# A change to a kernel

A Trainium2 kernel in Tile for eight cores. Each change is traced through the code before it is run; then its result is given, and at the end why.

## The inputs

From the reference program:

~~~python
D_MODEL = 1024
BATCH = 1
SEQ = 2048
DEPTH = 1
D_MIX = 2 * D_MODEL
D_SSD = D_MIX // 2
SSD_HEAD_DIM = 64
SSD_HEADS = D_SSD // SSD_HEAD_DIM
SSD_GROUPS = 2
HEADS_PER_GROUP = SSD_HEADS // SSD_GROUPS
D_STATE = 128
SSD_CONV = 4
CHUNK = 128
D_XBC = D_SSD + 2 * SSD_GROUPS * D_STATE
D_CF = D_MIX - D_SSD
CF_KERNEL = 31
D_FF = 4 * D_MODEL
D_IN_PROJ = D_SSD + D_XBC + SSD_HEADS + 2 * D_CF
EPS = 1e-5
kernel_name = "hymba_style_ssd_conformer_hybrid"
_first_inputs = setup_float32
_narrow_inputs = setup_float32
~~~

The reference program's inputs, by name, type and shape, before any split over the cores:

~~~text
x: bfloat16 [1, 2048, 1024]
c: bfloat16 [1, 1024]
w_ada: bfloat16 [1, 1024, 6144]
b_ada: bfloat16 [1, 6144]
norm_mix_w: bfloat16 [1, 1024]
w_in: bfloat16 [1, 1024, 4624]
conv_ssd_w: bfloat16 [1, 4, 1536]
conv_ssd_b: bfloat16 [1, 1536]
dt_bias: bfloat16 [1, 16]
a_log: bfloat16 [1, 16]
d_skip: bfloat16 [1, 16]
ssd_norm_w: bfloat16 [1, 1024]
conv_cf_w: bfloat16 [1, 31, 1024]
conv_cf_b: bfloat16 [1, 1024]
cf_ln_w: bfloat16 [1, 1024]
cf_ln_b: bfloat16 [1, 1024]
w_out: bfloat16 [1, 2048, 1024]
norm_mlp_w: bfloat16 [1, 1024]
w_mlp1: bfloat16 [1, 1024, 4096]
w_mlp2: bfloat16 [1, 4096, 1024]
norm_final_w: bfloat16 [1024]
~~~

## The kernel

This version passes the check below. Parts that the changes do not touch are left out, as marked.

~~~python
import random
import concourse.bass as bass
import concourse.tile as tile
from concourse import mybir
F32 = mybir.dt.float32
BF = mybir.dt.bfloat16
AF = mybir.ActivationFunctionType
OP = mybir.AluOpType
AX = mybir.AxisListType
P = 128
D = 1024
KB = 8
T = 256
HALO = 32
TE = T + HALO
SEQ = 2048
DFF = 4096
NH = 16
EPS = 1e-5
GROUPS = [list(range(8))]
C_Z, C_XBC, C_DT, C_A, C_B, C_END = 0, 1024, 2560, 2576, 3600, 4624
def input_shard_spec():
    ax = ("core_a", "core_b", "hbm")
    return {
        "w_ada": (None, ax, None),
        "c": (None, ax),
    }
class Arena:
    def __init__(self, pool, limit):
        self.pool, self.limit, self.specs, self.off = pool, limit, {}, {}
    def want(self, name, shape, dtype, t0, t1, at=None):
        n = 1
        for s in shape[1:]:
            n *= s
        size = (n * mybir.dt.size(dtype) + 31) // 32 * 32
        self.specs[name] = (shape, dtype, t0, t1, size, at)
# ... lines 37 to 66 left out
    def __call__(self, name):
        shape, dtype, _, _, _, _ = self.specs[name]
        return self.pool.tile(list(shape), dtype, name=name, tag=name, offset=self.off[name])
def kernel(tc, ins, outs):
# ... lines 71 to 73 left out
    V, S, G, PE, SY = nc.vector, nc.scalar, nc.gpsimd, nc.tensor, nc.sync
    with (
        tc.tile_pool(name="big", bufs=1) as big,
# ... lines 77 to 79 left out
    ):
        pass
        A = Arena(big, 207 * 1024)
        W = A.want
# ... lines 84 to 92 left out
        for i in range(4, 8):
            W(f"w2_{i}", [P, 4, 1024], BF, 120, 159)
        W("identb", [P, P], BF, 0, 200)
        W("identf", [P, P], F32, 0, 200)
        W("onesb", [P, P], BF, 0, 200)
        W("params", [P, 108], F32, 0, 200)
        W("scw", [P, 48], F32, 0, 39)
        W("mod", [P, 48], F32, 0, 200)
        W("amix", [P, 8], F32, 0, 200)
        W("amlp", [P, 8], F32, 0, 200)
        W("gmix", [P, D], BF, 60, 130)
        W("gmlp", [P, D], BF, 60, 200)
        W("wf", [P, D], BF, 60, 200)
        W("xt", [P, 2, D], BF, 0, 130)
        W("x2", [P, 2, D], F32, 110, 200)
        W("mhalf", [P, T], F32, 0, 200)
        W("smallf", [P, 64], F32, 0, 200)
        W("halom", [P, 8], F32, 0, 39)
        W("dskip", [P, 8], F32, 0, 59)
        W("hd", [16, 4], F32, 0, 39)
        W("prow", [P, P], BF, 0, 5)
        W("prow2", [48, P], BF, 0, 5)
        W("ca", [P, 8], F32, 0, 5)
        W("cab", [P, 2], BF, 0, 30)
        W("wada0", [P, 2048], BF, 0, 8)
        W("wada1", [P, 4096], BF, 0, 35)
        W("mp0", [P, 16], F32, 0, 10)
        W("mp1", [P, 32], F32, 0, 39)
        W("ms0", [16, P], F32, 0, 10)
        W("ms1", [32, P], F32, 0, 39)
        W("mr0", [16, 8, P], F32, 0, 10)
        W("mr1", [32, 8, P], F32, 0, 59)
        W("xh", [HALO, D], BF, 0, 10)
        W("sqj", [P, D], BF, 0, 10)
        W("xs", [P, 2, D], BF, 0, 10)
        W("xsh", [HALO, D], BF, 0, 10)
        W("xsT", [P, KB, TE], BF, 0, 12)
        W("hT", [P, KB, TE], BF, 10, 69)
# ... lines 131 to 146 left out
        W("Dt", [P, NH], F32, 14, 59)
        W("dgx", [P, 48, P], BF, 0, 39)
        W("xbT", [P, 12, 260], BF, 15, 39)
        W("xbS", [P, 12, T], BF, 20, 100)
# ... lines 151 to 160 left out
        W("hin", [P, 8, P], BF, 25, 100)
        W("y1", [P, KB, T], BF, 36, 100)
        for i in range(2):
            W(f"th{i}", [P, TE], F32, 40, 69)
        W("uT", [P, KB, TE], BF, 40, 75)
        W("U4", [P, 32, 285], BF, 45, 90)
        W("cwr", [P, 2, 4, 32], BF, 0, 60)
        W("cw", [P, 256], F32, 40, 60)
        W("m32", [P, 32], BF, 0, 60)
        W("cfw", [P, 256, 32], BF, 40, 90)
        W("sz", [P, KB, T], BF, 60, 105)
        W("uu", [P, KB, 2, T], BF, 80, 110)
        W("mean", [P, T], F32, 85, 110)
        W("var", [P, T], F32, 85, 110)
        W("rstdu", [P, T], F32, 85, 110)
        W("ut", [P, KB, T], BF, 85, 110)
        W("uo", [P, KB, T], BF, 90, 119)
        W("yg", [P, KB, T], BF, 95, 112)
        W("ysq", [P, KB, T], BF, 95, 112)
        W("rstdy", [P, 2, T], F32, 95, 112)
        W("yo", [P, KB, T], BF, 95, 119)
        W("xs2", [P, 2, D], BF, 115, 135)
        W("sqj2", [P, D], BF, 115, 135)
# ... lines 184 to 192 left out
        def ps(pool, shape, dtype=F32):
            tag = {id(pmm): "mm", id(pr): "r", id(pt): "t"}[id(pool)]
            tp_n[0] += 1
            return pool.tile(list(shape), dtype, tag=tag, name=f"{tag}{tp_n[0]}")
        identf = A("identf")
        G.memset(identf[:], 0.0)
        G.affine_select(out=identf[:], in_=identf[:], compare_op=OP.not_equal, fill=1.0,
                        base=0, pattern=[[-1, P]], channel_multiplier=1)
        identb = A("identb")
        V.tensor_copy(identb[:], identf[:])
        smallf = A("smallf")
        halom = A("halom")
        G.memset(halom[:], 1.0)
        G.memset(halom[:, 0:1], 0.0)
        mhalf = A("mhalf")
        G.memset(mhalf[:], -0.5)
        onesb = A("onesb")
        G.memset(onesb[:], 1.0)
        onesr = A("onesr")
        G.memset(onesr[:], 1.0)
        selc = A("selc")
        G.memset(selc[:], 0.0)
        for base in (0, -32, -64):
            G.affine_select(out=selc[:], in_=selc[:], compare_op=OP.not_equal, fill=1.0,
                            base=base, pattern=[[-1, 16]], channel_multiplier=1)
        trim = A("trim")
        G.memset(trim[:], 1.0)
        G.affine_select(out=trim[:], in_=trim[:], compare_op=OP.is_ge, fill=0.0,
                        base=0, pattern=[[1, P]], channel_multiplier=-1)
        m32 = A("m32")
        G.memset(m32[:], 0.0)
        for base in (0, -32, -64, -96):
            G.affine_select(out=m32[:], in_=m32[:], compare_op=OP.not_equal, fill=0.5,
                            base=base, pattern=[[-1, 32]], channel_multiplier=1)
        pid_s = nc.sync.partition_id()
        ca = A("ca")
        cin = big.tile([P, 1], BF, name="cin", tag="cin", offset=A.off["sqj"])
        S.dma_start(out=cin[:], in_=ins["c"].rearrange("o k -> k o"), allow_slow_non_contiguous=True)
        wada0, wada1 = A("wada0"), A("wada1")
        S.dma_start(out=wada0[:], in_=ins["w_ada"][0, :, 0:2048])
        xt = A("xt")
        xh = A("xh")
        for t in range(2):
            SY.dma_start(out=xt[:, t, :], in_=x[0, bass.ds(pid_s * T + t * P, P), :])
        SY.dma_start(out=xh[:], in_=x[0, bass.ds((pid_s * T + (SEQ - HALO)) % SEQ, HALO), :])
        prow, prow2 = A("prow"), A("prow2")
        r0 = 0
        PO = {}
        for nm, cnt in (("b_ada", 48), ("norm_mix_w", 8), ("norm_mlp_w", 8), ("conv_ssd_b", 12),
                        ("ssd_norm_w", 8), ("conv_cf_b", 8), ("cf_ln_w", 8), ("cf_ln_b", 8)):
            S.dma_start(out=prow[r0:r0 + cnt, :], in_=ins[nm][0, :].rearrange("(b p) -> b p", p=P))
            PO[nm] = r0
            r0 += cnt
        S.dma_start(out=prow2[:], in_=ins["conv_ssd_w"][0].rearrange("k (b p) -> (k b) p", p=P))
        cwr = A("cwr")
        G.memset(cwr[:], 0.0)
        ccw = ins["conv_cf_w"][0]
        hd = A("hd")
        for j, nm in enumerate(("dt_bias", "a_log")):
            G.dma_start(out=hd[:, j:j + 1], in_=ins[nm][0, :].rearrange("(h o) -> h o", o=1),
                        allow_slow_non_contiguous=True)
        dskip = A("dskip")
        for hh in range(2):
            G.dma_start(
                out=dskip[hh * 64:(hh + 1) * 64, :],
                in_=ins["d_skip"][0, :].rearrange("(b h) -> h b", h=2)[hh:hh + 1, :].broadcast_to([64, 8]),
                allow_slow_non_contiguous=True)
        wxbc, wglu, wz = A("wxbc"), A("wglu"), A("wz")
        w3 = w_in[0].rearrange("(kb p) c -> p kb c", p=P)
        SY.dma_start(out=wxbc[:, :, 1536:1552], in_=w3[:, :, C_DT:C_A])
        SY.dma_start(out=wxbc[:, :, 0:768], in_=w3[:, :, C_XBC:C_XBC + 768])
        SY.dma_start(out=wxbc[:, :, 768:1536], in_=w3[:, :, C_XBC + 768:C_DT])
        S.dma_start(out=wada1[:], in_=ins["w_ada"][0, :, 2048:6144])
        for q in range(2):
            SY.dma_start(out=wglu[:, :, q * 512:(q + 1) * 512], in_=w3[:, :, C_A + q * 512:C_A + (q + 1) * 512])
            SY.dma_start(out=wglu[:, :, 1024 + q * 512:1024 + (q + 1) * 512],
                         in_=w3[:, :, C_B + q * 512:C_B + (q + 1) * 512])
        SY.dma_start(out=wz[:], in_=w3[:, :, 0:1024])
        wo = [A("wo0"), A("wo1")]
        wov = ins["w_out"][0].rearrange("(kb p) c -> p kb c", p=P)
        S.activation(out=ca[:, 0:1], in_=cin[:], func=AF.Exp, scale=-1.0)
        V.tensor_scalar(out=ca[:, 1:2], in0=ca[:, 0:1], scalar1=1.0, scalar2=None, op0=OP.add)
        V.reciprocal(ca[:, 2:3], ca[:, 1:2])
        cab = A("cab")
        V.tensor_tensor(out=cab[:, 0:1], in0=ca[:, 2:3], in1=cin[:], op=OP.mult)
        params = A("params")
        scw = A("scw")
        mod = A("mod")
        def mod_part(wt, nblk, mp, ms, mr, lo):
            pm = ps(pt, [P, nblk])
            for j in range(nblk):
                PE.matmul(pm[:, j:j + 1], lhsT=wt[:, j * P:(j + 1) * P], rhs=cab[:, 0:1], start=True, stop=True)
            V.tensor_copy(mp[:], pm[:])
            pm2 = ps(pt, [nblk, P])
            PE.transpose(pm2[:], mp[:], identf[:])
            V.tensor_copy(ms[:], pm2[:])
            with tc.collective(replica_groups=GROUPS, shared_outs=[mr[:]], sems=1) as cc:
                (recv,) = cc.sems
                inc = cc.remote_dma_broadcast_einops(mr[:], ms[:], remote_sem=recv, repeat="R p f -> S p R f")
                cc.wait_inc(recv, inc, acquire=[mr[:]])
            pm3 = ps(pt, [P, nblk])
            for r in range(8):
                PE.matmul(pm3[:], lhsT=mr[:, r, :], rhs=identf[0:nblk, 0:nblk], start=(r == 0), stop=(r == 7))
            V.tensor_tensor(out=mod[:, lo:lo + nblk], in0=pm3[:], in1=params[:, lo:lo + nblk], op=OP.add)
        mod_tiles0 = (A("mp0"), A("ms0"), A("mr0"))
        xs, xsh = A("xs"), A("xsh")
        sqj = A("sqj")
        ss = smallf
        for t in range(2):
            S.activation(out=sqj[:], in_=xt[:, t, :], func=AF.Square, accum_out=ss[:, t:t + 1])
        S.activation(out=sqj[0:HALO, :], in_=xh[:], func=AF.Square, accum_out=ss[0:HALO, 2:3])
        def rstd_cols(dst, src, n, p=P):
            V.tensor_scalar(out=dst, in0=src, scalar1=1.0 / D, scalar2=EPS, op0=OP.mult, op1=OP.add)
            G.tensor_tensor(out=dst, in0=dst, in1=mhalf[0:p, 0:n], op=OP.pow)
        rstd_cols(ss[:, 4:6], ss[:, 0:2], 2)
        rstd_cols(ss[0:HALO, 6:7], ss[0:HALO, 2:3], 1, HALO)
        for t in range(2):
            V.tensor_scalar(out=xs[:, t, :], in0=xt[:, t, :], scalar1=ss[:, 4 + t:5 + t], scalar2=None, op0=OP.mult)
        V.tensor_scalar(out=xsh[:], in0=xh[:], scalar1=ss[0:HALO, 6:7], scalar2=None, op0=OP.mult)
        pp = ps(pr, [P, 108], BF)
        PE.transpose(pp[:], prow[0:108, :], identb[0:108, 0:108])
        V.tensor_copy(params[:], pp[:])
        pp2 = ps(pr, [P, 48], BF)
        PE.transpose(pp2[:], prow2[:], identb[0:48, 0:48])
        V.tensor_copy(scw[:], pp2[:])
        mod_part(wada0, 16, *mod_tiles0, 0)
        xsT = A("xsT")
        for k in range(KB):
            px = ps(pmm, [P, TE], BF)
            PE.transpose(px[:, 0:HALO], xsh[:, k * P:(k + 1) * P], identb[0:HALO, 0:HALO])
            for t in range(2):
                PE.transpose(px[:, HALO + t * P:HALO + (t + 1) * P], xs[:, t, k * P:(k + 1) * P], identb[:])
            if k % 2:
                S.copy(xsT[:, k, :], px[:])
            else:
                V.tensor_copy(xsT[:, k, :], px[:])
        dgx = A("dgx")
        for i in range(48):
            G.tensor_scalar(out=dgx[:, i, :], in0=identb[:], scalar1=scw[:, i:i + 1], scalar2=None, op0=OP.mult)
        amix, amlp = A("amix"), A("amlp")
        V.scalar_tensor_tensor(out=amix[:], in0=mod[:, 8:16], scalar=1.0,
                               in1=params[:, PO["norm_mix_w"]:PO["norm_mix_w"] + 8], op0=OP.add, op1=OP.mult)
        hT = A("hT")
        for k in range(KB):
            V.tensor_scalar(out=hT[:, k, :], in0=xsT[:, k, :], scalar1=amix[:, k:k + 1], scalar2=mod[:, k:k + 1],
                            op0=OP.mult, op1=OP.add)
        pid_v = nc.vector.partition_id()
        V.tensor_scalar(out=hT[:, :, 0:HALO], in0=hT[:, :, 0:HALO], scalar1=halom[:, bass.ds(pid_v, 1)],
                        scalar2=None, op0=OP.mult)
        pdt = ps(pt, [16, T])
        for k in range(KB):
            PE.matmul(pdt[:], lhsT=wxbc[:, k, 1536:1552], rhs=hT[:, k, HALO:TE], start=(k == 0), stop=(k == KB - 1))
        dt1, dt2, dt3, dtv, la, acs, wst = (A(n) for n in ("dt1", "dt2", "dt3", "dtv", "la", "acs", "wst"))
        S.activation(out=hd[:, 2:3], in_=hd[:, 1:2], func=AF.Exp)
        S.activation(out=dt1[:], in_=pdt[:], func=AF.Abs, bias=hd[:, 0:1])
        S.activation(out=dt1[:], in_=dt1[:], func=AF.Exp, scale=-1.0)
        S.activation(out=dt2[:], in_=dt1[:], func=AF.Ln, bias=1.0)
        V.tensor_scalar(out=dt3[:], in0=pdt[:], scalar1=hd[:, 0:1], scalar2=0.0, op0=OP.add, op1=OP.max)
        V.tensor_tensor(out=dtv[:], in0=dt2[:], in1=dt3[:], op=OP.add)
        V.tensor_scalar(out=la[:], in0=dtv[:], scalar1=hd[:, 2:3], scalar2=-1.0, op0=OP.mult, op1=OP.mult)
        V.tensor_tensor_scan(out=acs[:], data0=onesr[:], data1=la[:], initial=0.0, op0=OP.mult, op1=OP.add)
        acs3, acsr = A("acs3"), A("acsr")
        G.memset(acs3[:], 0.0)
        V.tensor_copy(acs3[0:16, :], acs[:])
        V.tensor_tensor(out=acsr[:], in0=acs[:], in1=acs3[0:16, :], op=OP.subtract)
        V.tensor_copy(acs3[32:48, :], acsr[:])
        mid = big.tile([16, T], BF, name="midb", tag="midb", offset=A.off["dt1"])
        V.tensor_copy(mid[:], acsr[:])
        V.tensor_tensor(out=acs3[64:80, :], in0=acsr[:], in1=mid[:], op=OP.subtract)
        S.activation(out=wst[:], in_=acs[:], func=AF.Exp, scale=-1.0, bias=acs[:, T - 1:T])
        V.tensor_tensor(out=wst[:], in0=wst[:], in1=dtv[:], op=OP.mult)
        ptk = ps(pt, [P, 6, 16])
        for j, src in enumerate((acs, dtv, wst)):
            for t in range(2):
                PE.transpose(ptk[:, 2 * j + t, :], src[:, t * P:(t + 1) * P], identf[0:16, 0:16])
# ... lines 368 to 402 left out
        V.scalar_tensor_tensor(out=amlp[:], in0=mod[:, 32:40], scalar=1.0,
                               in1=params[:, PO["norm_mlp_w"]:PO["norm_mlp_w"] + 8], op0=OP.add, op1=OP.mult)
# ... lines 405 to 438 left out
        with tc.collective(replica_groups=GROUPS, shared_outs=[rcv[:]], sems=1) as cc:
            (recv,) = cc.sems
            inc = cc.remote_dma_broadcast_einops(rcv[:], pay[:], remote_sem=recv, rearrange="R p S f -> S p R f")
            cc.wait_inc(recv, inc, acquire=[rcv[:]])
        pre, hst, hin = A("pre"), A("hst"), A("hin")
        G.memset(pre[:, 0, :], 0.0)
# ... lines 445 to 447 left out
        for j in range(1, 7):
            for hh in range(2):
                cs = slice(hh * 64, hh * 64 + 64)
                V.scalar_tensor_tensor(out=hst[:, cs], in0=hst[:, cs], scalar=dec[:, j, hh:hh + 1],
                                       in1=rcv[:, j, cs], op0=OP.mult, op1=OP.add)
            V.tensor_copy(pre[:, j + 1, :], hst[:])
        with tc.collective(replica_groups=GROUPS, shared_outs=[hin[:]], sems=1) as cc:
            (recv,) = cc.sems
            inc = cc.remote_dma_broadcast_einops(hin[:], pre[:], remote_sem=recv, rearrange="R p S f -> S p R f")
            cc.wait_inc(recv, inc, acquire=[hin[:]])
        y1 = A("y1")
        for hp in range(8):
            g = hp // 4
            V.tensor_tensor(out=E[:, 2 * hp:2 * hp + 2, :], in0=E[:, 2 * hp:2 * hp + 2, :],
                            in1=cbm[:, g:g + 1, :].broadcast_to([P, 2, 384]), op=OP.mult)
            py = ps(pr, [P, T])
            for j in range(2):
                h = 2 * hp + j
                rows = slice(64 * j, 64 * j + 64)
                PE.matmul(py[rows, :], lhsT=xdt[:, 0, h * 64:(h + 1) * 64], rhs=E[:, h, 0:T],
                          start=True, stop=False)
                PE.matmul(py[rows, P:T], lhsT=xdt[:, 1, h * 64:(h + 1) * 64], rhs=E[:, h, T:384],
                          start=False, stop=True)
            V.scalar_tensor_tensor(out=y1[:, hp, :], in0=xbS[:, hp, :], scalar=dskip[:, hp:hp + 1],
                                   in1=py[:], op0=OP.mult, op1=OP.add)
            G.tensor_tensor(out=EA[:, 2 * hp:2 * hp + 2, :], in0=EA[:, 2 * hp:2 * hp + 2, :],
                            in1=xbS[:, 10 + g:11 + g, :].broadcast_to([P, 2, T]), op=OP.mult)
        cwv = ccw.rearrange("k (b q c) -> b q k c", b=8, q=4)
        for s in range(4):
            for h in range(2):
                for bb in range(4):
                    for q in range(4):
                        rr = bb * 32 + q * 8
                        g0 = 1 if s == 0 else 0
                        k0 = 4 * g0 + s - 1
                        (S if s % 2 else SY).dma_start(
                            out=cwr[rr + g0:rr + 8, h, s, :],
                            in_=cwv[h * 4 + bb, q, k0:31:4, :])
        uT = A("uT")
        ths = [A("th0"), A("th1")]
        U4 = A("U4")
        cw = A("cw")
        for h in range(2):
            pcw = ps(pt, [P, P], BF)
            PE.transpose(pcw[:], cwr[:, h, :, :].rearrange("p s c -> p (s c)"), identb[:])
            V.tensor_copy(cw[:, h * P:(h + 1) * P], pcw[:])
        cfw = A("cfw")
        for h in range(8):
            G.tensor_tensor(out=cfw[:, h * 32:(h + 1) * 32, :],
                            in0=m32[:].unsqueeze(1).broadcast_to([P, 32, 32]),
                            in1=cw[:, h * 32:(h + 1) * 32].unsqueeze(2).broadcast_to([P, 32, 32]), op=OP.mult)
        for i in range(8):
            pa = ps(pmm, [P, TE])
            pb = ps(pmm, [P, TE])
            for k in range(KB):
                PE.matmul(pb[:], lhsT=wglu[:, k, D + i * P:D + (i + 1) * P], rhs=hT[:, k, :],
                          start=(k == 0), stop=(k == KB - 1))
            for k in range(KB):
                PE.matmul(pa[:], lhsT=wglu[:, k, i * P:(i + 1) * P], rhs=hT[:, k, :],
                          start=(k == 0), stop=(k == KB - 1))
            th = ths[i % 2]
            S.activation(out=th[:], in_=pb[:], func=AF.Tanh, scale=0.5)
            V.scalar_tensor_tensor(out=uT[:, i, :], in0=th[:], scalar=1.0, in1=pa[:], op0=OP.add, op1=OP.mult)
            for s in range(4):
                n = 285 if s < 3 else 284
                for q in range(4):
                    (SY if q % 2 else S).dma_start(out=U4[32 * s:32 * s + 32, i * 4 + q, 0:n],
                                                   in_=uT[32 * q:32 * q + 32, i, s + 1:s + 1 + n])
        for i in range(2):
            SY.dma_start(out=wo[1 - i][:], in_=wov[:, 8 * (1 - i):8 * (1 - i) + 8, :])
        sz = A("sz")
        for i in range(8):
            pz = ps(pmm, [P, T])
            for k in range(KB):
                PE.matmul(pz[:], lhsT=wz[:, k, i * P:(i + 1) * P], rhs=hT[:, k, HALO:TE],
                          start=(k == 0), stop=(k == KB - 1))
            S.activation(out=sz[:, i, :], in_=pz[:], func=AF.Silu)
        gmix, gmlp, wf = A("gmix"), A("gmlp"), A("wf")
        S.dma_start(out=wf[:], in_=ins["norm_final_w"].rearrange("(o d) -> o d", o=1).broadcast_to([P, D]))
        for dst, col in ((gmix, 16), (gmlp, 40)):
            for half in range(2):
                pg = ps(pr, [P, 512])
                for b in range(4):
                    bb = half * 4 + b
                    PE.matmul(pg[:, b * P:(b + 1) * P],
                              lhsT=mod[:, col + bb:col + bb + 1].broadcast_to([P, P]), rhs=identf[:],
                              start=True, stop=True)
                V.tensor_copy(dst[:, half * 512:(half + 1) * 512], pg[:])
        uu = A("uu")
        ccb = PO["conv_cf_b"]
        for i in range(8):
            pc = ps(pmm, [P, T])
            for g in range(8):
                for q in range(4):
                    PE.matmul(pc[32 * q:32 * q + 32, :], lhsT=cfw[:, (i * 4 + q) * 8 + g, :],
                              rhs=U4[:, i * 4 + q, 4 * g:4 * g + T], start=(g == 0), stop=(g == 7))
            S.activation(out=uu[:, i, 0, :], in_=pc[:], func=AF.Identity, bias=params[:, ccb + i:ccb + i + 1])
            V.tensor_tensor(out=uu[:, i, 1, :], in0=uu[:, i, 0, :], in1=uu[:, i, 0, :], op=OP.mult)
        pst = ps(pt, [P, 2, T])
        for i in range(8):
            PE.matmul(pst[:], lhsT=onesb[:], rhs=uu[:, i, :, :], start=(i == 0), stop=(i == 7))
        mean, var, rstdu = A("mean"), A("var"), A("rstdu")
        V.tensor_scalar(out=mean[:], in0=pst[:, 0, :], scalar1=1.0 / D, scalar2=None, op0=OP.mult)
        V.tensor_tensor(out=rstdu[:], in0=mean[:], in1=mean[:], op=OP.mult)
        V.scalar_tensor_tensor(out=var[:], in0=pst[:, 1, :], scalar=1.0 / D, in1=rstdu[:],
                               op0=OP.mult, op1=OP.subtract)
        V.tensor_scalar(out=var[:], in0=var[:], scalar1=0.0, scalar2=EPS, op0=OP.max, op1=OP.add)
        G.tensor_tensor(out=rstdu[:], in0=var[:], in1=mhalf[:], op=OP.pow)
        ut, uo = A("ut"), A("uo")
        lw, lb = PO["cf_ln_w"], PO["cf_ln_b"]
        for i in range(8):
            V.tensor_tensor(out=ut[:, i, :], in0=uu[:, i, 0, :], in1=mean[:], op=OP.subtract)
            V.tensor_tensor(out=ut[:, i, :], in0=ut[:, i, :], in1=rstdu[:], op=OP.mult)
            S.activation(out=uo[:, i, :], in_=ut[:, i, :], func=AF.Silu, scale=params[:, lw + i:lw + i + 1],
                         bias=params[:, lb + i:lb + i + 1])
        x2 = A("x2")
        yg, ysq, rstdy, yo = A("yg"), A("ysq"), A("rstdy"), A("yo")
        acc = {}
        for t in range(2):
            for n in range(2):
                acc[t, n] = ps(pmm, [P, 512])
        for t in range(2):
            for kb in range(8):
                for n in range(2):
                    PE.matmul(acc[t, n][:], lhsT=uo[:, kb, t * P:(t + 1) * P],
                              rhs=wo[1][:, kb, n * 512:(n + 1) * 512], start=(kb == 0), stop=False)
        for hp in range(8):
            py = ps(pr, [P, T])
            for j in range(2):
                h = 2 * hp + j
                PE.matmul(py[64 * j:64 * j + 64, :], lhsT=hin[:, hp, 64 * j:64 * j + 64], rhs=EA[:, h, :],
                          start=True, stop=True)
            V.tensor_tensor(out=y1[:, hp, :], in0=y1[:, hp, :], in1=py[:], op=OP.add)
            G.tensor_tensor(out=yg[:, hp, :], in0=y1[:, hp, :], in1=sz[:, hp, :], op=OP.mult)
            V.tensor_tensor(out=ysq[:, hp, :], in0=yg[:, hp, :], in1=yg[:, hp, :], op=OP.mult)
        sn = PO["ssd_norm_w"]
        for g in range(2):
            pg = ps(pt, [P, T])
            for i in range(4):
                PE.matmul(pg[:], lhsT=onesb[:], rhs=ysq[:, 4 * g + i, :], start=(i == 0), stop=(i == 3))
            V.tensor_scalar(out=rstdy[:, g, :], in0=pg[:], scalar1=1.0 / 512, scalar2=EPS, op0=OP.mult, op1=OP.add)
            G.tensor_tensor(out=rstdy[:, g, :], in0=rstdy[:, g, :], in1=mhalf[:], op=OP.pow)
            for i in range(4 * g, 4 * g + 4):
                V.scalar_tensor_tensor(out=yo[:, i, :], in0=yg[:, i, :], scalar=params[:, sn + i:sn + i + 1],
                                       in1=rstdy[:, g, :], op0=OP.mult, op1=OP.mult)
        w1 = [A(f"w1_{i}") for i in range(8)]
        w1v = ins["w_mlp1"][0].rearrange("(kb p) c -> p kb c", p=P)
        for i in range(8):
            SY.dma_start(out=w1[i][:], in_=w1v[:, :, i * 512:(i + 1) * 512])
        xs2, sqj2, h2T = A("xs2"), A("sqj2"), A("h2T")
        for t in range(2):
            for kb in range(8):
                for n in range(2):
                    PE.matmul(acc[t, n][:], lhsT=yo[:, kb, t * P:(t + 1) * P],
                              rhs=wo[0][:, kb, n * 512:(n + 1) * 512], start=False, stop=(kb == 7))
            for n in range(2):
                cs = slice(n * 512, (n + 1) * 512)
                V.tensor_tensor(out=x2[:, t, cs], in0=acc[t, n][:], in1=gmix[:, cs], op=OP.mult)
                G.tensor_tensor(out=x2[:, t, cs], in0=x2[:, t, cs], in1=xt[:, t, cs], op=OP.add)
            S.activation(out=sqj2[:], in_=x2[:, t, :], func=AF.Square, accum_out=ss[:, 8 + t:9 + t])
            rstd_cols(ss[:, 10 + t:11 + t], ss[:, 8 + t:9 + t], 1)
            V.tensor_scalar(out=xs2[:, t, :], in0=x2[:, t, :], scalar1=ss[:, 10 + t:11 + t], scalar2=None, op0=OP.mult)
            pxt = ps(pt, [P, D], BF)
            for b in range(8):
                PE.transpose(pxt[:, b * P:(b + 1) * P], xs2[:, t, b * P:(b + 1) * P], identb[:])
            for b in range(8):
                if b % 2:
# ... lines 615 to 634 left out
        for t in range(2):
# ... lines 636 to 650 left out
            with tc.collective(replica_groups=GROUPS, shared_outs=[oall[t][:]], sems=1) as cc:
                (recv,) = cc.sems
                inc = cc.remote_dma_broadcast_einops(oall[t][:], ob[:, t, :], remote_sem=recv,
                                                     repeat="R p f -> S p R f")
                cc.wait_inc(recv, inc, acquire=[oall[t][:]])
            ov = out[0].rearrange("(r t p) d -> t p r d", t=2, p=P)
            for rr in range(2):
                SY.dma_start(out=ov[t, :, rr * 4:(rr + 1) * 4, :], in_=oall[t][:, rr * 4:(rr + 1) * 4, :])
~~~

## The check

Each version is built for the chip and then run in the instruction-level simulator with its race detector on. The run must end, and the outputs must be finite and agree with the reference within bounds. A version can fail by a data race, a semaphore race, a deadlock, NaN or inf, wrong values, a read of memory that it has not written, or a refusal by the build. The simulator fills memory that was never written with NaN and refuses most reads of bytes that still belong to an earlier tile. Tile gives a tile its slot at its first write; tiles of one tag take their slots in the order in which the code first writes them, while other ready work may be reordered; a deadlock over slots is found when the kernel is built.

## Change 1, to the kernel above

~~~diff
--- before.py
+++ after.py
@@ -105,7 +105,7 @@
         W("wf", [P, D], BF, 60, 200)
         W("xt", [P, 2, D], BF, 0, 130)
         W("x2", [P, 2, D], F32, 110, 200)
-        W("mhalf", [P, T], F32, 0, 200)
+        W("mhalf", [P, 8], F32, 0, 200)
         W("smallf", [P, 64], F32, 0, 200)
         W("halom", [P, 8], F32, 0, 39)
         W("dskip", [P, 8], F32, 0, 59)
@@ -119,9 +119,9 @@
         W("mp0", [P, 16], F32, 0, 10)
         W("mp1", [P, 32], F32, 0, 39)
         W("ms0", [16, P], F32, 0, 10)
-        W("ms1", [32, P], F32, 0, 39)
-        W("mr0", [16, 8, P], F32, 0, 10)
-        W("mr1", [32, 8, P], F32, 0, 59)
+        W("ms1", [16, 2, P], F32, 0, 39)
+        W("mr0", [P, P], F32, 0, 10)
+        W("mr1", [P, 2, P], F32, 0, 59)
         W("xh", [HALO, D], BF, 0, 10)
         W("sqj", [P, D], BF, 0, 10)
         W("xs", [P, 2, D], BF, 0, 10)
@@ -164,15 +164,18 @@
             W(f"th{i}", [P, TE], F32, 40, 69)
         W("uT", [P, KB, TE], BF, 40, 75)
         W("U4", [P, 32, 285], BF, 45, 90)
-        W("cwr", [P, 2, 4, 32], BF, 0, 60)
+        W("ccr", [32, D], BF, 0, 60)
+        W("sel16", [P, 16], F32, 0, 60)
+        W("gmb", [P, 48], BF, 0, 80)
         W("cw", [P, 256], F32, 40, 60)
         W("m32", [P, 32], BF, 0, 60)
         W("cfw", [P, 256, 32], BF, 40, 90)
         W("sz", [P, KB, T], BF, 60, 105)
         W("uu", [P, KB, 2, T], BF, 80, 110)
         W("mean", [P, T], F32, 85, 110)
-        W("var", [P, T], F32, 85, 110)
-        W("rstdu", [P, T], F32, 85, 110)
+        W("ucol", [P, 32], F32, 85, 110)
+        W("ycol", [P, 32], F32, 95, 112)
+        W("rstdu", [P, T], BF, 85, 110)
         W("ut", [P, KB, T], BF, 85, 110)
         W("uo", [P, KB, T], BF, 90, 119)
         W("yg", [P, KB, T], BF, 95, 112)
@@ -215,6 +218,8 @@
         for base in (0, -32, -64):
             G.affine_select(out=selc[:], in_=selc[:], compare_op=OP.not_equal, fill=1.0,
                             base=base, pattern=[[-1, 16]], channel_multiplier=1)
+        sel16 = A("sel16")
+        V.tensor_reduce(out=sel16[:], in_=identf[:].rearrange("p (r q) -> p q r", q=16), axis=AX.X, op=OP.add)
         trim = A("trim")
         G.memset(trim[:], 1.0)
         G.affine_select(out=trim[:], in_=trim[:], compare_op=OP.is_ge, fill=0.0,
@@ -227,9 +232,9 @@
         pid_s = nc.sync.partition_id()
         ca = A("ca")
         cin = big.tile([P, 1], BF, name="cin", tag="cin", offset=A.off["sqj"])
-        S.dma_start(out=cin[:], in_=ins["c"].rearrange("o k -> k o"), allow_slow_non_contiguous=True)
+        SY.dma_start(out=cin[:], in_=ins["c"].rearrange("o k -> k o"), allow_slow_non_contiguous=True)
         wada0, wada1 = A("wada0"), A("wada1")
-        S.dma_start(out=wada0[:], in_=ins["w_ada"][0, :, 0:2048])
+        SY.dma_start(out=wada0[:], in_=ins["w_ada"][0, :, 0:2048])
         xt = A("xt")
         xh = A("xh")
         for t in range(2):
@@ -238,19 +243,19 @@
         prow, prow2 = A("prow"), A("prow2")
         r0 = 0
         PO = {}
-        for nm, cnt in (("b_ada", 48), ("norm_mix_w", 8), ("norm_mlp_w", 8), ("conv_ssd_b", 12),
-                        ("ssd_norm_w", 8), ("conv_cf_b", 8), ("cf_ln_w", 8), ("cf_ln_b", 8)):
-            S.dma_start(out=prow[r0:r0 + cnt, :], in_=ins[nm][0, :].rearrange("(b p) -> b p", p=P))
+        for nm, cnt, eng in (("b_ada", 48, S), ("norm_mix_w", 8, S), ("norm_mlp_w", 8, G), ("conv_ssd_b", 12, G),
+                             ("ssd_norm_w", 8, G), ("conv_cf_b", 8, G), ("cf_ln_w", 8, G), ("cf_ln_b", 8, G)):
+            eng.dma_start(out=prow[r0:r0 + cnt, :], in_=ins[nm][0, :].rearrange("(b p) -> b p", p=P))
             PO[nm] = r0
             r0 += cnt
         S.dma_start(out=prow2[:], in_=ins["conv_ssd_w"][0].rearrange("k (b p) -> (k b) p", p=P))
-        cwr = A("cwr")
-        G.memset(cwr[:], 0.0)
-        ccw = ins["conv_cf_w"][0]
         hd = A("hd")
         for j, nm in enumerate(("dt_bias", "a_log")):
-            G.dma_start(out=hd[:, j:j + 1], in_=ins[nm][0, :].rearrange("(h o) -> h o", o=1),
+            S.dma_start(out=hd[:, j:j + 1], in_=ins[nm][0, :].rearrange("(h o) -> h o", o=1),
                         allow_slow_non_contiguous=True)
+        ccr = A("ccr")
+        G.memset(ccr[0:1, :], 0.0)
+        G.dma_start(out=ccr[1:32, :], in_=ins["conv_cf_w"][0])
         dskip = A("dskip")
         for hh in range(2):
             G.dma_start(
@@ -262,7 +267,7 @@
         SY.dma_start(out=wxbc[:, :, 1536:1552], in_=w3[:, :, C_DT:C_A])
         SY.dma_start(out=wxbc[:, :, 0:768], in_=w3[:, :, C_XBC:C_XBC + 768])
         SY.dma_start(out=wxbc[:, :, 768:1536], in_=w3[:, :, C_XBC + 768:C_DT])
-        S.dma_start(out=wada1[:], in_=ins["w_ada"][0, :, 2048:6144])
+        SY.dma_start(out=wada1[:], in_=ins["w_ada"][0, :, 2048:6144])
         for q in range(2):
             SY.dma_start(out=wglu[:, :, q * 512:(q + 1) * 512], in_=w3[:, :, C_A + q * 512:C_A + (q + 1) * 512])
             SY.dma_start(out=wglu[:, :, 1024 + q * 512:1024 + (q + 1) * 512],
@@ -283,18 +288,30 @@
             for j in range(nblk):
                 PE.matmul(pm[:, j:j + 1], lhsT=wt[:, j * P:(j + 1) * P], rhs=cab[:, 0:1], start=True, stop=True)
             V.tensor_copy(mp[:], pm[:])
-            pm2 = ps(pt, [nblk, P])
-            PE.transpose(pm2[:], mp[:], identf[:])
-            V.tensor_copy(ms[:], pm2[:])
+            nh = nblk // 16
+            pm2 = ps(pt, [16, nh, P])
+            for i in range(nh):
+                PE.transpose(pm2[:, i, :], mp[:, i * 16:(i + 1) * 16], identf[:])
+            msv = ms[:] if nh == 2 else ms[:].unsqueeze(1)
+            V.tensor_copy(msv, pm2[:])
             with tc.collective(replica_groups=GROUPS, shared_outs=[mr[:]], sems=1) as cc:
                 (recv,) = cc.sems
-                inc = cc.remote_dma_broadcast_einops(mr[:], ms[:], remote_sem=recv, repeat="R p f -> S p R f")
+                pat = "R p h f -> S (R p) h f" if nh == 2 else "R p f -> S (R p) f"
+                inc = cc.remote_dma_broadcast_einops(mr[:], ms[:], remote_sem=recv, repeat=pat)
                 cc.wait_inc(recv, inc, acquire=[mr[:]])
             pm3 = ps(pt, [P, nblk])
-            for r in range(8):
-                PE.matmul(pm3[:], lhsT=mr[:, r, :], rhs=identf[0:nblk, 0:nblk], start=(r == 0), stop=(r == 7))
+            for i in range(nh):
+                src = mr[:, i, :] if nh == 2 else mr[:]
+                PE.matmul(pm3[:, i * 16:(i + 1) * 16], lhsT=src, rhs=sel16[:], start=True, stop=True)
             V.tensor_tensor(out=mod[:, lo:lo + nblk], in0=pm3[:], in1=params[:, lo:lo + nblk], op=OP.add)
         mod_tiles0 = (A("mp0"), A("ms0"), A("mr0"))
+        pp = ps(pr, [P, 108], BF)
+        PE.transpose(pp[:], prow[0:108, :], identb[0:108, 0:108])
+        V.tensor_copy(params[:], pp[:])
+        pp2 = ps(pr, [P, 48], BF)
+        PE.transpose(pp2[:], prow2[:], identb[0:48, 0:48])
+        V.tensor_copy(scw[:], pp2[:])
+        mod_part(wada0, 16, *mod_tiles0, 0)
         xs, xsh = A("xs"), A("xsh")
         sqj = A("sqj")
         ss = smallf
@@ -309,13 +326,6 @@
         for t in range(2):
             V.tensor_scalar(out=xs[:, t, :], in0=xt[:, t, :], scalar1=ss[:, 4 + t:5 + t], scalar2=None, op0=OP.mult)
         V.tensor_scalar(out=xsh[:], in0=xh[:], scalar1=ss[0:HALO, 6:7], scalar2=None, op0=OP.mult)
-        pp = ps(pr, [P, 108], BF)
-        PE.transpose(pp[:], prow[0:108, :], identb[0:108, 0:108])
-        V.tensor_copy(params[:], pp[:])
-        pp2 = ps(pr, [P, 48], BF)
-        PE.transpose(pp2[:], prow2[:], identb[0:48, 0:48])
-        V.tensor_copy(scw[:], pp2[:])
-        mod_part(wada0, 16, *mod_tiles0, 0)
         xsT = A("xsT")
         for k in range(KB):
             px = ps(pmm, [P, TE], BF)
@@ -326,9 +336,6 @@
                 S.copy(xsT[:, k, :], px[:])
             else:
                 V.tensor_copy(xsT[:, k, :], px[:])
-        dgx = A("dgx")
-        for i in range(48):
-            G.tensor_scalar(out=dgx[:, i, :], in0=identb[:], scalar1=scw[:, i:i + 1], scalar2=None, op0=OP.mult)
         amix, amlp = A("amix"), A("amlp")
         V.scalar_tensor_tensor(out=amix[:], in0=mod[:, 8:16], scalar=1.0,
                                in1=params[:, PO["norm_mix_w"]:PO["norm_mix_w"] + 8], op0=OP.add, op1=OP.mult)
@@ -339,6 +346,10 @@
         pid_v = nc.vector.partition_id()
         V.tensor_scalar(out=hT[:, :, 0:HALO], in0=hT[:, :, 0:HALO], scalar1=halom[:, bass.ds(pid_v, 1)],
                         scalar2=None, op0=OP.mult)
+        dgx = A("dgx")
+        for i in range(12):
+            V.tensor_tensor(out=dgx[:, 4 * i:4 * i + 4, :], in0=identb[:].unsqueeze(1).broadcast_to([P, 4, P]),
+                            in1=scw[:, 4 * i:4 * i + 4].unsqueeze(2).broadcast_to([P, 4, P]), op=OP.mult)
         pdt = ps(pt, [16, T])
         for k in range(KB):
             PE.matmul(pdt[:], lhsT=wxbc[:, k, 1536:1552], rhs=hT[:, k, HALO:TE], start=(k == 0), stop=(k == KB - 1))
@@ -472,30 +483,25 @@
                                    in1=py[:], op0=OP.mult, op1=OP.add)
             G.tensor_tensor(out=EA[:, 2 * hp:2 * hp + 2, :], in0=EA[:, 2 * hp:2 * hp + 2, :],
                             in1=xbS[:, 10 + g:11 + g, :].broadcast_to([P, 2, T]), op=OP.mult)
-        cwv = ccw.rearrange("k (b q c) -> b q k c", b=8, q=4)
-        for s in range(4):
-            for h in range(2):
-                for bb in range(4):
-                    for q in range(4):
-                        rr = bb * 32 + q * 8
-                        g0 = 1 if s == 0 else 0
-                        k0 = 4 * g0 + s - 1
-                        (S if s % 2 else SY).dma_start(
-                            out=cwr[rr + g0:rr + 8, h, s, :],
-                            in_=cwv[h * 4 + bb, q, k0:31:4, :])
+        for i in range(2):
+            SY.dma_start(out=wo[1 - i][:], in_=wov[:, 8 * (1 - i):8 * (1 - i) + 8, :])
         uT = A("uT")
         ths = [A("th0"), A("th1")]
         U4 = A("U4")
         cw = A("cw")
-        for h in range(2):
-            pcw = ps(pt, [P, P], BF)
-            PE.transpose(pcw[:], cwr[:, h, :, :].rearrange("p s c -> p (s c)"), identb[:])
-            V.tensor_copy(cw[:, h * P:(h + 1) * P], pcw[:])
+        pcw = ps(pt, [P, 8, 32], BF)
+        for b in range(8):
+            PE.transpose(pcw[:, b, :], ccr[:, b * P:(b + 1) * P], identb[0:32, 0:32])
+        cwq = cw[:].rearrange("p (b q g) -> p b q g", q=4, g=8)
+        for s in range(4):
+            for q in range(4):
+                V.tensor_copy(cwq[32 * s:32 * s + 32, :, q, :],
+                              pcw[32 * q:32 * q + 32].rearrange("p b (g s) -> p b g s", s=4)[:, :, :, s])
         cfw = A("cfw")
-        for h in range(8):
-            G.tensor_tensor(out=cfw[:, h * 32:(h + 1) * 32, :],
-                            in0=m32[:].unsqueeze(1).broadcast_to([P, 32, 32]),
-                            in1=cw[:, h * 32:(h + 1) * 32].unsqueeze(2).broadcast_to([P, 32, 32]), op=OP.mult)
+        for h in range(16):
+            G.tensor_tensor(out=cfw[:, h * 16:(h + 1) * 16, :],
+                            in0=m32[:].unsqueeze(1).broadcast_to([P, 16, 32]),
+                            in1=cw[:, h * 16:(h + 1) * 16].unsqueeze(2).broadcast_to([P, 16, 32]), op=OP.mult)
         for i in range(8):
             pa = ps(pmm, [P, TE])
             pb = ps(pmm, [P, TE])
@@ -508,13 +514,14 @@
             th = ths[i % 2]
             S.activation(out=th[:], in_=pb[:], func=AF.Tanh, scale=0.5)
             V.scalar_tensor_tensor(out=uT[:, i, :], in0=th[:], scalar=1.0, in1=pa[:], op0=OP.add, op1=OP.mult)
-            for s in range(4):
-                n = 285 if s < 3 else 284
-                for q in range(4):
-                    (SY if q % 2 else S).dma_start(out=U4[32 * s:32 * s + 32, i * 4 + q, 0:n],
-                                                   in_=uT[32 * q:32 * q + 32, i, s + 1:s + 1 + n])
-        for i in range(2):
-            SY.dma_start(out=wo[1 - i][:], in_=wov[:, 8 * (1 - i):8 * (1 - i) + 8, :])
+            if i % 4 == 3:
+                i0 = i - 3
+                U4v = U4[:].rearrange("p (i q) n -> p i q n", q=4)
+                for sh in range(4):
+                    n = 285 if s < 3 else 284
+                    for q in range(4):
+                        SY.dma_start(out=U4v[32 * s:32 * s + 32, i0:i0 + 4, q, 0:n],
+                                     in_=uT[32 * q:32 * q + 32, i0:i0 + 4, s + 1:s + 1 + n])
         sz = A("sz")
         for i in range(8):
             pz = ps(pmm, [P, T])
@@ -524,15 +531,17 @@
             S.activation(out=sz[:, i, :], in_=pz[:], func=AF.Silu)
         gmix, gmlp, wf = A("gmix"), A("gmlp"), A("wf")
         S.dma_start(out=wf[:], in_=ins["norm_final_w"].rearrange("(o d) -> o d", o=1).broadcast_to([P, D]))
+        gmb = A("gmb")
+        V.tensor_copy(gmb[:], mod[:])
         for dst, col in ((gmix, 16), (gmlp, 40)):
             for half in range(2):
                 pg = ps(pr, [P, 512])
                 for b in range(4):
                     bb = half * 4 + b
                     PE.matmul(pg[:, b * P:(b + 1) * P],
-                              lhsT=mod[:, col + bb:col + bb + 1].broadcast_to([P, P]), rhs=identf[:],
+                              lhsT=gmb[:, col + bb:col + bb + 1].broadcast_to([P, P]), rhs=identb[:],
                               start=True, stop=True)
-                V.tensor_copy(dst[:, half * 512:(half + 1) * 512], pg[:])
+                S.copy(dst[:, half * 512:(half + 1) * 512], pg[:])
         uu = A("uu")
         ccb = PO["conv_cf_b"]
         for i in range(8):
@@ -543,16 +552,28 @@
                               rhs=U4[:, i * 4 + q, 4 * g:4 * g + T], start=(g == 0), stop=(g == 7))
             S.activation(out=uu[:, i, 0, :], in_=pc[:], func=AF.Identity, bias=params[:, ccb + i:ccb + i + 1])
             V.tensor_tensor(out=uu[:, i, 1, :], in0=uu[:, i, 0, :], in1=uu[:, i, 0, :], op=OP.mult)
-        pst = ps(pt, [P, 2, T])
-        for i in range(8):
-            PE.matmul(pst[:], lhsT=onesb[:], rhs=uu[:, i, :, :], start=(i == 0), stop=(i == 7))
-        mean, var, rstdu = A("mean"), A("var"), A("rstdu")
-        V.tensor_scalar(out=mean[:], in0=pst[:, 0, :], scalar1=1.0 / D, scalar2=None, op0=OP.mult)
-        V.tensor_tensor(out=rstdu[:], in0=mean[:], in1=mean[:], op=OP.mult)
-        V.scalar_tensor_tensor(out=var[:], in0=pst[:, 1, :], scalar=1.0 / D, in1=rstdu[:],
-                               op0=OP.mult, op1=OP.subtract)
-        V.tensor_scalar(out=var[:], in0=var[:], scalar1=0.0, scalar2=EPS, op0=OP.max, op1=OP.add)
-        G.tensor_tensor(out=rstdu[:], in0=var[:], in1=mhalf[:], op=OP.pow)
+        pst = ps(pt, [P, 4])
+        for t in range(2):
+            for j in range(2):
+                for i in range(8):
+                    PE.matmul(pst[:, 2 * j + t:2 * j + t + 1], lhsT=uu[:, i, j, t * P:(t + 1) * P], rhs=onesb[:, 0:1],
+                              start=(i == 0), stop=(i == 7))
+        uc = A("ucol")
+        mean, rstdu = A("mean"), A("rstdu")
+        V.tensor_scalar(out=uc[:, 0:4], in0=pst[:], scalar1=1.0 / D, scalar2=None, op0=OP.mult)
+        V.tensor_tensor(out=uc[:, 4:6], in0=uc[:, 0:2], in1=uc[:, 0:2], op=OP.mult)
+        V.tensor_tensor(out=uc[:, 6:8], in0=uc[:, 2:4], in1=uc[:, 4:6], op=OP.subtract)
+        V.tensor_scalar(out=uc[:, 6:8], in0=uc[:, 6:8], scalar1=0.0, scalar2=EPS, op0=OP.max, op1=OP.add)
+        G.tensor_tensor(out=uc[:, 8:10], in0=uc[:, 6:8], in1=mhalf[:, 0:2], op=OP.pow)
+        pbc = ps(pt, [P, 2, T])
+        for t in range(2):
+            PE.matmul(pbc[:, 0, t * P:(t + 1) * P], lhsT=uc[:, t:t + 1].broadcast_to([P, P]), rhs=identf[:],
+                      start=True, stop=True)
+        V.tensor_copy(mean[:], pbc[:, 0, :])
+        for t in range(2):
+            PE.matmul(pbc[:, 1, t * P:(t + 1) * P], lhsT=uc[:, 8 + t:9 + t].broadcast_to([P, P]), rhs=identf[:],
+                      start=True, stop=True)
+        S.copy(rstdu[:], pbc[:, 1, :])
         ut, uo = A("ut"), A("uo")
         lw, lb = PO["cf_ln_w"], PO["cf_ln_b"]
         for i in range(8):
@@ -581,15 +602,24 @@
             G.tensor_tensor(out=yg[:, hp, :], in0=y1[:, hp, :], in1=sz[:, hp, :], op=OP.mult)
             V.tensor_tensor(out=ysq[:, hp, :], in0=yg[:, hp, :], in1=yg[:, hp, :], op=OP.mult)
         sn = PO["ssd_norm_w"]
+        yc = A("ycol")
+        pyc = ps(pt, [P, 4])
         for g in range(2):
-            pg = ps(pt, [P, T])
-            for i in range(4):
-                PE.matmul(pg[:], lhsT=onesb[:], rhs=ysq[:, 4 * g + i, :], start=(i == 0), stop=(i == 3))
-            V.tensor_scalar(out=rstdy[:, g, :], in0=pg[:], scalar1=1.0 / 512, scalar2=EPS, op0=OP.mult, op1=OP.add)
-            G.tensor_tensor(out=rstdy[:, g, :], in0=rstdy[:, g, :], in1=mhalf[:], op=OP.pow)
-            for i in range(4 * g, 4 * g + 4):
-                V.scalar_tensor_tensor(out=yo[:, i, :], in0=yg[:, i, :], scalar=params[:, sn + i:sn + i + 1],
-                                       in1=rstdy[:, g, :], op0=OP.mult, op1=OP.mult)
+            for t in range(2):
+                for i in range(4):
+                    PE.matmul(pyc[:, 2 * g + t:2 * g + t + 1], lhsT=ysq[:, 4 * g + i, t * P:(t + 1) * P],
+                              rhs=onesb[:, 0:1], start=(i == 0), stop=(i == 3))
+        V.tensor_scalar(out=yc[:, 0:4], in0=pyc[:], scalar1=1.0 / 512, scalar2=EPS, op0=OP.mult, op1=OP.add)
+        G.tensor_tensor(out=yc[:, 4:8], in0=yc[:, 0:4], in1=mhalf[:, 0:4], op=OP.pow)
+        pyb = ps(pt, [P, 2, T])
+        for g in range(2):
+            for t in range(2):
+                PE.matmul(pyb[:, g, t * P:(t + 1) * P], lhsT=yc[:, 4 + 2 * g + t:5 + 2 * g + t].broadcast_to([P, P]),
+                          rhs=identf[:], start=True, stop=True)
+        S.copy(rstdy[:], pyb[:])
+        for i in range(8):
+            V.scalar_tensor_tensor(out=yo[:, i, :], in0=yg[:, i, :], scalar=params[:, sn + i:sn + i + 1],
+                                   in1=rstdy[:, i // 4, :], op0=OP.mult, op1=OP.mult)
         w1 = [A(f"w1_{i}") for i in range(8)]
         w1v = ins["w_mlp1"][0].rearrange("(kb p) c -> p kb c", p=P)
         for i in range(8):
~~~

### Trace

1. Hunks in order.
 - Specs: `mhalf` shrinks to [P, 8]; `ms1`, `mr0`, `mr1` are reshaped; `cwr` and `var` go; `ccr`, `sel16`, `gmb`, `ucol`, `ycol` are new; `rstdu` becomes BF.
 - `sel16` is reduced from `identf`; loads change queues (S, SY, G); `ccr` is loaded.
 - `mod_part` uses `(R p)` on partitions and `sel16`; it and the `params`/`scw` transposes move earlier.
 - `dgx` goes to VectorE in 12 steps and moves after `hT`.
 - 128 `cwr` DMAs go; `wo` loads move up; `pcw` is one tile, copied to `cw` in 16 pieces; `cfw` in 16 steps.
 - `U4` loads are batched per four `i`, with loop name `sh`.
 - `gmb` feeds `gmix`/`gmlp`; LayerNorm and SSD statistics become columns, then broadcasts by matmul.

2. `mhalf` at 8 columns. Printed readers take `mhalf[0:p, 0:n]` with n of 1 or 2, `0:2`, and `0:4`. All fit in 8. The two full-width reads are replaced in the same diff.

3. `sel16`. `identf[:].rearrange("p (r q) -> p q r", q=16)` is summed over r (8 terms), so sel16[p, q] = 1 when p mod 16 = q. In `mod_part`, `mr` row 16R+p holds core R's block p. The matmul gives out[f, q] = sum over R of mr[16R+q, f], the sum wanted in column q. For nblk 32, half i yields columns 16i to 16i+15. Shapes: `pm2` [16, nh, 128], `ms[:].unsqueeze(1)` [16, 1, 128] for the first part, [16, 2, 128] for the second. The groups in `pm3` are single matmuls on disjoint columns, so a second `start=True` clears bits only and leaves finished data, as the Trainium skill's PSUM page says. This closes.

4. Moved loads and `mod_part`. `prow` rows 0 to 107 are written by S and G DMAs (48+8+8+12+8+8+8+8 = 108), and the transpose reads exactly `prow[0:108, :]`. `cab` is computed above the new call, from `cin`; `cin` sits at the offset of `sqj`, whose first write still follows the last `cin` read in code order. `params` is written before `mod_part` adds `params[:, 0:16]`. Closed by that code order, which Tile turns into waits.

5. `dgx`. Step i writes blocks 4i to 4i+3; i=0 covers 0..3, i=6 covers 24..27, i=11 covers 44..47. Identity broadcast on axis 1 times `scw` broadcast on axis 2 gives diag(scw[:, n]). Both inputs begin at partition 0 in SBUF, so the quadrant hazard does not arise.

6. `ccr` to `cw`. Row 0 is memset, rows 1 to 31 are the 31 taps, so row 4g+s is tap 4g+s-1, matching the former `k0 = 4 * g0 + s - 1`. `pcw[:, b, :]` is the [128, 32] transpose of a [32, 128] block with a 32×32 identity. The copy for (s, q) writes [32, 8, 8] at partitions 32s, from PSUM partitions 32q. Column b*32+q*8+g equals the old h*128+bb*32+q*8+g with b = 4h+bb. Reads of 2-byte PSUM elements at element-aligned addresses are allowed, and `cw` is fp32 in SBUF. All 256 columns on all 128 partitions are filled. After this loop Python's `s` holds 3.

7. `cfw`: 16 steps of 16 columns cover 256. `m32` and `cw` both start at partition 0. Fine.

8. `U4`. Which `s` do the new DMAs use? The lines are `for sh in range(4):`, `n = 285 if s < 3 else 284`, and `out=U4v[32 * s:32 * s + 32, i0:i0 + 4, q, 0:n]`, `in_=uT[32 * q:32 * q + 32, i0:i0 + 4, s + 1:s + 1 + n]`. Nothing in the body uses `sh`. The enclosing GLU loop binds `i`, `pa`, `pb`, `k`, `th`; none binds `s`. The name is therefore the leftover from step 6, s = 3, and no NameError arises.
 - i=3, i0=0: sh=0, q=0 writes U4 partitions 96..127, blocks (0..3, q=0), columns 0..283, from uT columns 4..287. sh=1, 2, 3 write the same bytes again.
 - i=7, i0=4: the same for blocks i 4..7.
 The columns end at 288 = TE, so the access is in bounds, and shapes [32, 4, 284] agree. The rewrites carry equal data and Tile orders writes to one tile, so no race follows. Partitions 0..95 of `U4` receive nothing.

9. Does another line fill partitions 0..95? No printed line memsets `U4`, and the omitted ranges lie before `U4 = A("U4")` (447 and earlier) or after the convolution (615 on). The reader is `rhs=U4[:, i * 4 + q, 4 * g:4 * g + T]`, all 128 partitions, first at i=0, g=0, q=0, columns 0..255. On 96 partitions these bytes are either fresh memory or leftovers of an earlier tile in the arena. Their lifetimes (45 to 90 for `U4`) are placed over tiles dying by 39. Either way the read is of bytes this tile never wrote, on every core and schedule.

10. Remaining places. `wo` loads move before the GLU loop; their spec lines are left out, so the overlap with live tiles cannot be formed. Statistics: `pst` column 2j+t is closed by its own start/stop before the next opens, so cleared bits do no harm. `uc` 0:2 are means, 2:4 mean squares, 6:8 variances, 8:10 rstd. `pbc` and `pyb` are 2*256*4 = 2048 bytes, one bank; the copy of half 0 and the writes of half 1 are serialized by Tile. `rstdy[:, i // 4, :]` selects the right group. `gmb` copies the full `mod` after both parts (the second call is in left-out lines). GpSimd takes no PSUM operand in the new code.

11. Weighing. Certain fault: step 9, met at the first convolution matmul, with everything printed before it closing. The unknown place of `wo` is only a possibility. NaN downstream would be a consequence of the same unwritten read, which the simulator should report at the read itself. The forecast is a failed check from reading `U4` partitions 0 to 95 unwritten.

Verdict before the run: it reads memory that it has not written, or goes out of bounds (chance of passing: 3 in 100).

### Result

The version was refused by the build.

~~~text
ValueError: only gpsimd can initiate dmas that cast (dtypes that differ, or float32r to float32r), but attempted to cast in_=AP(tensor=DRamTensorHandle(name='dt_bias', shape=VecI64([1, 16]), dtype=dt.bfloat16, base_partition=0, manual_sbuf_range=None, manual_base_name=None, donated_from=None), offset=0, ap=[[1, 16], [1, 1]], const_val=None, runtime_checks=(), dep_tracking_offset=None) to out=AP(tensor=Tile(name='hd_177', shape=VecI64([128, 4]), dtype=dt.float32, base_partition=0, manual_sbuf_range=None, manual_base_name=None, donated_from=None), offset=0, ap=[[4, 16], [1, 1]], const_val=None, runtime_checks=(), dep_tracking_offset=None)
~~~

## Trying a fix

The message says that a DMA from `dt_bias`, bfloat16 [1, 16], into `hd`, float32 with row step 4, casts but is not issued by gpsimd. The spec `W("hd", [16, 4], F32, 0, 39)` gives the float32; the change turned `G.dma_start(out=hd[:, j:j + 1]` into `S.dma_start`, which the Trainium skill's page "DMA: Bandwidth & Descriptors" rules out for a cast. `a_log` shares the line. The repair must issue both loads from `G`; a bf16 staging tile would add needless copies. The other moved loads fill `cin`, `wada0`, `wada1` and `prow`, all BF and mostly on `S` before, so none newly casts. The build stopped before the separate slip of steps 8 and 9: `for sh in range(4)` leaves `s` at 3. Naming the loop variable `s` fills all four quadrants of `U4`.

~~~diff
--- before.py
+++ after.py
@@ -252,5 +252,5 @@
         hd = A("hd")
         for j, nm in enumerate(("dt_bias", "a_log")):
-            S.dma_start(out=hd[:, j:j + 1], in_=ins[nm][0, :].rearrange("(h o) -> h o", o=1),
+            G.dma_start(out=hd[:, j:j + 1], in_=ins[nm][0, :].rearrange("(h o) -> h o", o=1),
                         allow_slow_non_contiguous=True)
         ccr = A("ccr")
@@ -518,5 +518,5 @@
                 i0 = i - 3
                 U4v = U4[:].rearrange("p (i q) n -> p i q n", q=4)
-                for sh in range(4):
+                for s in range(4):
                     n = 285 if s < 3 else 284
                     for q in range(4):
~~~

With `G` issuing both `hd` loads, their cast is allowed, as in the passing kernel. With `s` from 0 to 3, the batched DMAs write all 128 partitions of `U4` with 285, 285, 285 and 284 columns, ending at 286, 287, 288 and 288 of `uT`, in bounds. No space is added. The remaining risk is the unseen placement of `wo0` and `wo1`, now loaded before the GLU loop and possibly over `wglu`, and the `(R p)` broadcast pattern. Chance of passing: 66 in 100.

The patched version passed the check.

The pass confirms that both hunks together suffice; no run tested either hunk alone, and the patched version was not run on a chip. All the loads of `cin`, `wada0`, `wada1` and `prow` were on `S` before, not only most of them. The patch cures the fault for the check. It gives up the move of the `dt_bias` and `a_log` loads off the Pool queue. A BF tile loaded on `S` and copied into `hd` by VectorE would be another place to mend.

## Why change 1 failed

The rule that decides the case is that a DMA which changes dtype may be issued from GpSimd alone, as the message and the Trainium skill's page "DMA: Bandwidth & Descriptors" both say. Before the change, `G.dma_start` protected the `hd` loads.

The second fault is read from the code, and no run showed it by itself: a Python loop whose body uses another name repeats one slice, and the rest of the tile stays unwritten.

On a chip. The build refuses this version, so no program exists and nothing reaches a chip.

The trace in hindsight. Step 4, headed "Moved loads and `mod_part`", checked `prow` row counts and `cab` order but never visited `S.dma_start(out=hd[:, j:j + 1], ...)`. Step 1 had noted that loads change queues; that a moved load stays legal on its new engine was assumed. `hd` is printed as F32. Other small vectors from `ins`, such as those for `prow`, go into BF tiles from the S queue, and the passing kernel loaded F32 `hd` and `dskip` through `G`. Together these point to bf16 inputs and a cast.

Steps 8 and 9 are sound about the code: `sh` is unused, and 96 partitions of `U4` stay unwritten. The patched version does not have that fault. Step 11 ranked it as first met, but a builder's refusal precedes any simulated read. Its words "with everything printed before it closing" are false: the `hd` load stands before that matmul, and no step had checked it. Step 9's remark about which earlier tiles lie under `U4` rests on lifetimes alone, since the computed offsets are not printed. The unseen place of `wo`, which step 10 left open, did no harm in the passing run.

To carry over. When a change puts a DMA on the sync or scalar queue, compare the dtypes of its source and destination first: if they differ, or both are float32r, the build refuses it.
